# A change to a kernel

A Trainium2 kernel in raw Bass. Each change is traced through the code before it is run; then its result is given, and at the end why.

## The inputs

From the reference program:

~~~python
D_MODEL = 1024
BATCH = 1
SEQ = 256
DEPTH = 2
HEAD_DIM = 64
ATT_HEADS = D_MODEL // HEAD_DIM
ATT_WIDTH = ATT_HEADS * HEAD_DIM
ROT_DIM = HEAD_DIM // 4
ROPE_THETA = 500000.0
DILATED_PATTERNS = ((128, 1), (512, 4), (2048, 16))
MAX_REACH = 2048
Q_BLOCK = 128
SSM_WIDTH = D_MODEL // 2
SSM_GROUP = 16
SSM_GROUPS = SSM_WIDTH // SSM_GROUP
SSM_STATE = 64
POOL_WIDTH = 2 * D_MODEL
POOL_WINDOWS = (2, 4, 8, 16)
POOL_GROUP = POOL_WIDTH // len(POOL_WINDOWS)
EVEN_IN = 4 * ATT_WIDTH + 2 * SSM_WIDTH
EVEN_OUT = ATT_WIDTH + SSM_WIDTH
ODD_IN = 2 * POOL_WIDTH
N_EVEN = (DEPTH + 1) // 2
N_ODD = DEPTH // 2
RMS_EPS = 1e-6
RET_HEAD_DIM = 128
RET_WIDTH = D_MODEL // 2
RET_HEADS = RET_WIDTH // RET_HEAD_DIM
HGRN_HEAD_DIM = 128
HGRN_WIDTH = D_MODEL - RET_WIDTH
HGRN_HEADS = HGRN_WIDTH // HGRN_HEAD_DIM
MIX_WIDTH = RET_WIDTH + HGRN_WIDTH
IN_WIDTHS = [RET_WIDTH] * 4 + [HGRN_WIDTH] * 5
IN_COLS = sum(IN_WIDTHS)
RET_CHUNK = 128
HGRN_CHUNK = 64
ROPE_BASE = 10000.0
def setup_inputs(seed=0):
    out = dict(first_inputs(seed))
    for name, value in second_inputs(seed + 1).items():
        if name != "x":
            out[name + "_2"] = value
    return out
def setup_inputs(seed=0):
    import zlib
    import numpy as np
    out = dict(_drawn_inputs(seed))
    spreads = {}
    factors = {'ssm_a_re': 8.0,
     'ssm_glu_b': 5.917,
     'norm1_g_2': 2.822,
     'ret_norm_g_2': 6.363,
     'hgrn_norm_g_2': 6.573,
     'lower_bounds_2': 8.0,
     'norm2_g_2': 4.292,
     'final_norm_g_2': 2.832}
    for name, (base, spread) in spreads.items():
        noise = np.random.default_rng([zlib.crc32(name.encode()), seed]).standard_normal(out[name].shape)
        drawn = base * np.exp(spread * noise) if base else spread * noise
        out[name] = __import__('jax').numpy.asarray(drawn.astype(out[name].dtype))
    for name, factor in factors.items():
        out[name] = (out[name] * factor).astype(out[name].dtype)
    return out
~~~

## The kernel

This version passes the check below. Parts that the changes do not touch are left out, as marked.

~~~python
from contextlib import ExitStack
import math
from itertools import product
import numpy as np
import concourse.bass as bass
from concourse import mybir
F32 = mybir.dt.float32
F32R = mybir.dt.float32r
U8 = mybir.dt.uint8
ALU = mybir.AluOpType
ACT = mybir.ActivationFunctionType
X = mybir.AxisListType.X
P = 128
S = 256
D = 1024
NT = S // P
# ... lines 17 to 25 left out
RH, RD = 4, 128
LEVELS = 8
NE, CAP, FF = 16, 32, 1024
# ... lines 29 to 33 left out
ONCE, HALVED = WHEEL, WHEEL + 1
# ... lines 35 to 66 left out
    mult = (d <= 128).astype(float) + ((d % 4 == 0) & (d <= 512)) + ((d % 16 == 0) & (d <= 2048))
# ... lines 68 to 107 left out
        self.eng, self.sem, self.n = eng, sem, 0
# ... lines 109 to 116 left out
def build(nc, a, out):
    with ExitStack() as ctx:
        def sb(name, shape, dt=F32):
            return ctx.enter_context(nc.sbuf_tensor(name, shape, dt))
        def sem(name):
            return ctx.enter_context(nc.semaphore(name))
# ... lines 123 to 125 left out
        with ExitStack() as names:
            ring, xs, board = [names.enter_context(nc.sbuf_tensor(n, shape, F32)) for n, shape in shared]
# ... lines 128 to 132 left out
        row = row_half[:, 0:D]
# ... lines 134 to 136 left out
        ssq = sb("ssq", [P, NT])
        std = sb("std", [P, NT])
        rstd = sb("rstd", [P, NT])
        DP = [ctx.enter_context(nc.psum_tensor(f"dense{i}", [P, 2, 512], F32)) for i in range(2)]
        WB = [ctx.enter_context(nc.psum_tensor(f"bank{i}", [P, 512], F32)) for i in range(4)]
# ... lines 142 to 178 left out
        rtmp = sb("rtmp", [P, 512])
# ... lines 180 to 183 left out
        eps = sb("eps", [P, 1])
# ... lines 185 to 236 left out
        at = [0]
# ... lines 238 to 250 left out
        wselT = next_area("p (i s) -> p i s", i=NT, s=P)
        sgate = next_area("p (n) -> p n", n=256)
        hid = next_area("p (m b) -> p m b", m=P, b=2)
        hidT = next_area("p (b c) -> p b c", b=2, c=P)
        ye = next_area("p (n) -> p n", n=256)
# ... lines 256 to 263 left out
        stat = sb("stat", [P, 8, 8])
# ... lines 265 to 284 left out
        FIRST2, OUT2, MOE = [], [], []
# ... lines 286 to 296 left out
        unit_done = sem("unit_done")
# ... lines 298 to 331 left out
        def slot_mem(s):
            return ring[:, s, :] if s < RING else board[:, EXTRA_AT + (s - RING) * SLOT:EXTRA_AT + (s - RING + 1) * SLOT]
# ... lines 334 to 353 left out
        row_in = sem("row_in")
        act_own, dve_own, pool_own = sem("act_own"), sem("dve_own"), sem("pool_own")
        x_ready = sem("x_ready")
        x_half = sem("x_half")
        std_ready = sem("std_ready")
# ... lines 359 to 442 left out
        ge_ps = sem("ge_ps")
        ge_sb = sem("ge_sb")
        xe_ps = sem("xe_ps")
        xe_sb = sem("xe_sb")
        gt_sb = sem("gt_sb")
        sg_sb = sem("sg_sb")
        hid_sb = sem("hid_sb")
# ... lines 450 to 460 stand in the diff
        mix_sb = sem("mix_sb")
        LV = 3 + 2 * (LEVELS - 1)
        PICKED = range(1, LEVELS - 2)
        PLAIN = [0, LEVELS - 2, LEVELS - 1, LEVELS]
        LP = 2 * len(PLAIN)
        block = ctx.enter_context(nc.Block())
        @block.sync
        def _(sp):
            sp.dma_start(vec[:], a["vectors"]).then_inc(vec_in, 16)
            for i in range(NT):
                sp.dma_start(x[:, i, :], a["x"][0][i * P:(i + 1) * P, :]).then_inc(x_in[i], 16)
            sp.dma_start(con[:, 0:P], a["constants"][:, 0:P]).then_inc(small_in, 16)
            src, _, _ = units[0]
            for k, landed_half in ((0, first_half), (4, landed[slot_no[0]])):
                sp.dma_start(slot_of(0)[:, k:k + 4], src[:, k:k + 4]).then_inc(landed_half, 16)
            def load(u):
                src, k, n = units[u]
                if free_at(place[u]):
                    sp.wait_ge(unit_done, free_at(place[u]))
                sp.dma_start(slot_of(u), src).then_inc(landed[slot_no[u]], 16)
            load(1)
            sp.dma_start(con[:, P:NCON], a["constants"][:, P:NCON]).then_inc(rest_in, 16)
            for u in range(2, FIRST2[0]):
                load(u)
            for l in range(2):
# ... lines 486 to 488 left out
                down = a["w_down_2"][l].rearrange("e (z p r) n -> e p z r n", z=2, r=4)
                def load_moe(e, j, turn=None):
                    u = MOE[l] + j
                    s = slot_no[u]
                    if turn is not None:
                        sp.wait_ge(unit_done, turn * (6 * TURN_E) + (u - WHEEL + 1))
                    elif j > HALVED:
                        sp.wait_ge(unit_done, u - (WHEEL if j - HALVED > WHEEL else WHEEL + 2) + 1)
                    elif s >= RING:
                        if s == RING:
                            sp.wait_ge(gm_sb, 4 * (l + 1))
                        sp.wait_ge(*((unit_done, OUT2[l] + 1), (rp_ps, RH * (l + 1)), (ho_ps, l + 1), (lg_ps, l + 1))[s - RING])
                    else:
                        sp.wait_ge(unit_done, free_at(place[u]))
                    j = j % 6
                    if j < 4:
                        src = halves[j % 2][bass.ds(e, 1), :, 4 * (j // 2):4 * (j // 2) + 4, :]
# ... lines 506 to 513 stand in the diff
                        src = down[bass.ds(e, 1), :, j - 4, :, :].rearrange("o p r n -> (o p) r n")
                        dst = slot_mem(s).rearrange("p (r n) -> p r n", r=4)
                    sp.dma_start(dst, src).then_inc(landed[s], 16)
                def load_half(n, last_use):
                    sp.wait_ge(*last_use)
                    src = down[HALVED // 6, :, 0, 2 * n:2 * n + 2, :].rearrange("p b n -> p (b n)")
                    sp.dma_start(half_mem[n], src).then_inc(half_in[n], 16)
                load_moe(0, 2)
                for u in range(OUT2[l], MOE[l]):
# ... lines 523 to 525 left out
                for j in range(6 * (HEAD_E + TURN_E)):
                    if j not in (2, 3, HALVED):
                        load_moe(j // 6, j)
                    if j == ONCE:
                        load_half(1, (lg_exp, 2 * (l + 1)))
                with sp.Fori(1, TURNS) as turn:
                    for j in range(6 * HEAD_E, 6 * (HEAD_E + TURN_E)):
# ... lines 533 to 542 stand in the diff
        def _(gp):
            own = Chain(gp, pool_own)
            g = nc.gpsimd
            g.memset(rtmp[:, 0:P], 0.0).then_inc(still_set, 1)
            gp.wait_ge(x_in[0], 16)
            gp.dma_start(b_rows, a["ssm_b"].rearrange("p (c f n) -> p c f n", c=4, f=2)).then_inc(bmat_in, 16)
            lo, hi = VEC["ssm_d"]
            for i in range(SL):
                gp.dma_start(skip[32 * i:32 * i + 32, :].rearrange("p (j c) -> p j c", j=4),
                             a["vectors"][:, lo:hi].rearrange("(j m) c -> m j c", j=4)).then_inc(skip_in, 16)
            gp.wait_ge(xt_ps, 4)
            gp.wait_ge(landed[slot_no[1]], 16)
            gp.dma_start(cmat, a["ssm_c"].rearrange("p (f t m) -> p f t m", f=2, t=SSM_TILES)).then_inc(cmat_in, 16)
            gp.wait_ge(rest_in, 16)
            for w, t in enumerate((q_tok, k_tok)):
                gp.wait_ge(dense_out, 3 + 2 * w)
                hv = t.rearrange("p i (h c) -> p i h c", c=HD)
                for i in range(NT):
# ... lines 561 to 563 left out
                    t4 = [rtmp[:, n * P:(n + 1) * P].rearrange("p (h c) -> p h c", c=8) for n in range(4)]
# ... lines 565 to 569 left out
                    g.tensor_tensor(x2, t4[2], t4[3], ALU.add).then_inc(rope_done, 1)
                    gp.wait_ge(rope_done, 4 * w + 2 * i + 2)
            for n in range(HEADS // 2):
                gp.wait_ge(summed, n + 1)
# ... lines 574 to 577 left out
                if n == 3:
                    gp.wait_ge(ssm_done, 1)
                    gp.dma_start(row[:], a["post_norm"][0:1, :].partition_broadcast(P)).then_inc(row_in, 16)
                    own.link(g.tensor_copy(gs_hi, gsT))
                    g.tensor_tensor(gs_lo, gsT, gs_hi.bitcast(F32), ALU.subtract).then_inc(gs_lo_done, 1)
            gp.wait_ge(pv_done, HEADS // 2)
            gp.dma_start(poolm, a["pool_mat"]).then_inc(pool_in, 16)
            gp.wait_ge(x_ready, 2)
            gp.dma_start(row[:], a["post_norm"][1:2, :].partition_broadcast(P)).then_inc(row_in, 16)
            gp.wait_ge(x_ready, 4)
            n_rot = 0
            for l in range(2):
                for w, t in enumerate((rq_tok, rk_tok)):
                    gp.wait_ge(dense_out, 26 + 11 * l + (1, 8)[w])
                    hv = t.rearrange("p i (h c) -> p i h c", c=RD)
                    for i in range(NT):
# ... lines 594 to 596 left out
                        t4 = [row[:, n * 256:(n + 1) * 256].rearrange("p (h c) -> p h c", c=64) for n in range(4)]
# ... lines 598 to 602 left out
                        g.tensor_tensor(x2, t4[2], t4[3], ALU.add).then_inc(rot_done, 1)
                        n_rot += 2
                        gp.wait_ge(rot_done, n_rot)
                gp.wait_ge(sel_ready, l + 1)
                with gp.Fori(0, NE) as e:
                    gp.wait_ge(csel_sb, e + (NE * l + 1))
                    gp.wait_ge(gt_ps, e + ((NE + 1) * l + 1))
                    for i in range(NT):
                        g.tensor_tensor(wsel[:, i], csel[:, i:i + 1, :].to_broadcast([P, 4, CAP]),
                                        aff[:, i, bass.ds(e, 1)].unsqueeze(2).to_broadcast([P, 4, CAP]),
                                        ALU.mult).then_inc(wsel_sb, 1)
# ... lines 614 to 619 stand in the diff
            s = nc.scalar
            def load_sqrt():
                own.link(s.activation(warm[:], eps[:], ACT.Sqrt))
            def rms(i, src):
                own.link(s.activation(xs[:, i, :], src, ACT.Square, accum_out=ssq[:, i:i + 1]))
                s.activation(std[:, i:i + 1], ssq[:, i:i + 1], ACT.Sqrt, scale=1.0 / D, bias=eps[:]).then_inc(std_ready, 1)
            def norm_between(last, k):
                load_sqrt()
                at = 2 * (k - 1)
                dense_rms = lambda i: rms_halves(i, DP[i], (half_ps, at + i + 1), (tile0_ps, k) if i == 0 else (unit_done, last + 1))
                sum_rms = lambda i: rms_halves(i, x[:, i, :].rearrange("p (b n) -> p b n", b=2), (sum_half, at + i + 1),
                                               (x_ready, at + i + 1))
# ... lines 632 to 639 left out
            def rms_halves(i, of, first, second):
                act.wait_ge(*first)
                own.link(s.activation(xs[:, i, 0:512], of[:, 0, :], ACT.Square, accum_out=stat[:, 7, 0:1]))
                own.go(s.activation(stat[:, 7, 1:2], stat[:, 7, 0:1], ACT.Identity, scale=1.0 / D, bias=eps[:]))
                act.wait_ge(*second)
                own.link(s.activation(xs[:, i, 512:1024], of[:, 1, :], ACT.Square, accum_out=ssq[:, i:i + 1]))
                s.activation(std[:, i:i + 1], ssq[:, i:i + 1], ACT.Sqrt, scale=1.0 / D, bias=stat[:, 7, 1:2]).then_inc(std_ready, 1)
            def gain_high(i, at):
                for half in range(2):
                    c = slice(4 * half, 4 * half + 4)
                    act.wait_ge(gained, 2 * (at + i) + half + 1)
                    s.activation(xT_r[:, c, i * P:(i + 1) * P], xs[:].rearrange("p i (c s) -> p c i s", c=DC)[:, c, i, :],
                                 ACT.Copy).then_inc(gain_hi, 1)
            def tok_out(u, dst, lo, scale=1.0, d=None):
                act.wait_ge(unit_done, u + 1)
                s.activation(dst[:, :, lo:lo + 512], DP[u % 2 if d is None else d][:], ACT.Copy, scale=scale).then_inc(dense_out, 1)
            def t_out(u, dst, c0, func=ACT.Copy, d=None):
                act.wait_ge(unit_done, u + 1)
# ... lines 658 to 673 left out
            s.activation(small[:, 8:10, :], small[:, 8:10, :], ACT.Sin, scale=TURN).then_inc(tiny, 1)
            act.wait_ge(xT_ready, 4)
            s.activation(x0_hi, xT[:], ACT.Copy).then_inc(x_hi_done, 1)
            for k in range(2):
                act.wait_ge(bmat_ps, 1)
                s.activation(bmat[:, 8 * k:8 * k + 8].rearrange("p t f m -> p (t f m)"), WB[k][:], ACT.Copy).then_inc(bmat_sb, 1)
            def sincos(c):
                act.wait_ge(frac_ready, 2)
                angle = cs[:, :, 4 * SB * c:4 * SB * (c + 1)]
                s.activation(angle, angle, ACT.Sin, scale=TURN).then_inc(cs_ready, 1)
            def blocks_in(j):
                act.wait_ge(u_ps, 1)
                s.activation(u_blocks.rearrange("p (c j) b -> p j c b", j=4)[:, j],
                             WB[j][:, 0:S].rearrange("p (c b) -> p c b", c=4), ACT.Copy).then_inc(u_sb, 1)
            def bpow_transposed(k):
                act.wait_ge(bt_ps, k + 1)
                both = bass.AP(tensor=cs.tensor, offset=B_AT + 2 * k * P, ap=[[BOARD, P], [2048, 2], [P, 2], [1, P]])
                s.activation(both, WB[2 + k % 2][:].rearrange("p (f t n) -> p f t n", f=2, t=2), ACT.Copy).then_inc(bt_sb, 1)
# ... lines 692 to 695 left out
            def tokens_out(i):
                act.wait_ge(yt_ps, 1)
                s.activation(yg.rearrange("p c (b i) -> p i c b", i=SL)[:, i],
                             WB[i][:, 0:S].rearrange("p (c b) -> p c b", c=4), ACT.Copy).then_inc(yg_ready, 1)
            def exps(n):
                for h in (2 * n, 2 * n + 1):
                    act.wait_ge(sc_max, 2 * h + 2)
                    e = esc[n % 2][:, h % 2]
                    s.activation(e[:, 0:1, :], e[:, 0:1, :], ACT.Exp, scale=-1.0, bias=nmax[:, h, 0:1],
                                 accum_out=esum[:, h, 0:1]).then_inc(sc_exp, 1)
                    s.activation(e[:, 1:3, :], e[:, 1:3, :], ACT.Exp, scale=-1.0, bias=nmax[:, h, 1:2],
                                 accum_out=esum[:, h, 1:2]).then_inc(sc_exp, 1)
            def high_part(u):
                act.wait_ge(landed[slot_no[u]], 16 * count_in[u])
                if high_place[u] > place[u] and free_at(high_place[u]):
                    act.wait_ge(unit_done, free_at(high_place[u]))
                s.activation(slot_of(u, True)[0], slot_of(u), ACT.Copy).then_inc(hi_done, 1)
            def high_half(u, half):
                if half == 0:
                    act.wait_ge(landed[slot_no[u]], 16 * count_in[u])
                    act.wait_ge(unit_done, free_at(high_place[u]))
                k = slice(4 * half, 4 * half + 4)
                s.activation(slot_of(u, True)[0][:, k], slot_of(u)[:, k], ACT.Copy).then_inc((hi_half, hi_done)[half], 1)
# ... lines 719 to 722 left out
            act.wait_ge(unit_done, 1)
            s.activation(u_steps, DP[0][:].rearrange("p z (c b i) -> p (z c) i b", c=2, i=SL), ACT.Copy).then_inc(dense_out, 1)
# ... lines 725 to 750 left out
            for b in range(8):
                act.wait_ge(qk_ps, b + 1)
                dst = (qT if b < 4 else kT)[:, 2 * (b % 4):2 * (b % 4) + 2, :]
                s.activation(dst, WB[b % 4][:].rearrange("p (c s) -> p c s", c=2), ACT.Copy).then_inc(qk_sb, 1)
                if b == 4:
                    s.activation(yg_hi, yg, ACT.Copy).then_inc(yg_hi_done, 1)
# ... lines 757 to 762 left out
            act.wait_ge(unit_done, 9)
            for c in range(4):
                s.activation(sg[:, c, :], DP[0][:, c // 2, (c % 2) * S:(c % 2 + 1) * S], ACT.Sigmoid,
                             bias=vc("glu_b", c)).then_inc(dense_out, 1)
# ... lines 767 to 779 left out
            def pool_high(g):
                act.wait_ge(mixed, g + 1)
                s.activation(mix_hi[:, 4 * g:4 * g + 4, :], u_rows[g % 2][:, :, PAD:PAD + S], ACT.Copy).then_inc(mix_sb, 1)
# ... lines 783 to 785 left out
            for b in range(2):
                act.wait_ge(mix_ps, b + 1)
                s.activation(mix_hi[:, 12 + 2 * b:14 + 2 * b, :], WB[b][:].rearrange("p (c s) -> p c s", c=2),
                             ACT.Copy).then_inc(mix_sb, 1)
# ... lines 790 to 806 left out
            for g, more in enumerate(((24, 25), (26,), (27,), ())):
# ... lines 808 to 810 left out
                s.activation(g_hi[:, 4 * g:4 * g + 4, :], gT[:, 4 * g:4 * g + 4, :], ACT.Copy).then_inc(g_hi_done, 1)
# ... lines 812 to 828 left out
            s.activation(lbt[:, 2, :], lbt[:, 0, :], ACT.Sigmoid, scale=-1.0).then_inc(lb_sig, 1)
            for l in range(2):
                u = FIRST2[l]
                if l:
                    high_part(u + 1)
                    for i in range(NT):
                        for half in range(2):
                            c = slice(4 * half, 4 * half + 4)
                            act.wait_ge(full_ready, 2 * i + half + 1)
                            s.activation(xT_r[:, c, i * P:(i + 1) * P], xs[:].rearrange("p i (c s) -> p c i s", c=DC)[:, c, i, :],
                                         ACT.Copy).then_inc(full_hi, 1)
# ... lines 840 to 843 left out
                for d in range(2):
                    high_part(u + 4 + d)
                    act.wait_ge(unit_done, u + d + 3)
                    z = DP[d][:].rearrange("p b (c s) -> p (b c) s", c=2)
                    s.activation(decays[:, 1 - d], z, ACT.Sigmoid).then_inc(dense_out, 1)
                    s.activation(k2[:, d], z, ACT.Sigmoid, scale=-1.0).then_inc(dense_out, 1)
                def mixed_keys(n):
# ... lines 851 to 855 left out
                    s.activation(kmix[n % 2].rearrange("p (m r n) -> p m r n", r=2, n=half),
                                 bass.AP(tensor=q2.tensor, offset=K2_AT, ap=dims), ACT.Copy).then_inc(km_ready, 1)
                def plain(n):
# ... lines 859 to 861 left out
                    for tl in range(NT):
                        src = WB[2 * (n % 2) + tl][:].rearrange("p (h t) -> p h t", h=RH)
                        if n in (0, LEVELS):
                            s.activation((cross if n else pairs)[:, tl], src, ACT.Copy).then_inc(lv_plain, 1)
                            continue
                        half = 1 << (n - 1)
                        for at in range(0, P, half):
                            rows, other = slice(at, at + half), slice(at ^ half, (at ^ half) + half)
# ... lines 870 to 888 left out
                for j in range(NT):
                    own.link(s.activation(rtmp[:], WB[2 + j][:], ACT.Square, scale=RD ** -0.5,
                                          accum_out=stat[:, 0, j:j + 1]))
                s.activation(stat[:, 1, 0:2], stat[:, 0, 0:2], ACT.Sqrt, scale=1.0 / 512, bias=eps[:]).then_inc(head_std, 1)
                tok_out(u + 6, rv_tok, 0, d=0)
                for w, t in enumerate((rqT, rkT)):
                    act.wait_ge(rt_ps, 2 * l + w + 1)
                    for b in range(2):
                        s.activation(t[:, 2 * b:2 * b + 2, :], WB[b][:].rearrange("p (c s) -> p c s", c=2),
                                     ACT.Copy).then_inc(rt_sb, 1)
# ... lines 899 to 903 left out
                for j in range(NT):
                    for h in range(RH):
                        own.link(s.activation(rtmp[:, 0:P], WB[2 + j][:, h * P:(h + 1) * P], ACT.Square,
                                              accum_out=stat[:, 2, 4 * j + h:4 * j + h + 1]))
                t_out(u + 8, rgT, 0, ACT.Silu, d=0)
                s.activation(stat[:, 3, :], stat[:, 2, :], ACT.Sqrt, scale=1.0 / RD, bias=eps[:]).then_inc(head_std, 1)
                load_sqrt()
                for i in range(NT):
                    act.wait_ge(x_ready, 5 + 6 * l + i)
                    rms(i, x[:, i, :])
                own.link(s.activation(warm[:], eps[:], ACT.Exp))
                act.wait_ge(lg_max, l + 1)
                for i in range(NT):
                    s.activation(affe[:, i, :], WB[0][:, NE * i:NE * i + NE], ACT.Exp, scale=rstd[:, i:i + 1],
                                 bias=stat[:, 5, i:i + 1], accum_out=stat[:, 6, i:i + 1]).then_inc(lg_exp, 1)
                with act.Fori(0, NE) as e:
                    act.wait_ge(unit_done, e * 6 + (MOE[l] + 4))
                    s.activation(sgate, WB[0][:, 0:256], ACT.Silu).then_inc(sg_sb, 1)
                    act.wait_ge(gt_ps, e + ((NE + 1) * l + 2))
                    s.activation(wselT, WB[1][:, 256:512].rearrange("p (i s) -> p i s", i=NT), ACT.Copy).then_inc(gt_sb, 1)
# ... lines 924 to 932 stand in the diff
            v = nc.vector
            tt, ts, stt = v.tensor_tensor, v.tensor_scalar, v.scalar_tensor_tensor
            v.memset(eps[:], EPS).then_inc(eps_set, 1)
            count = {"std": 0, "xt": 0, "hi": 0}
            def inverse(i):
# ... lines 938 to 945 stand in the diff
            def gain_out(i, name):
                for half in range(2):
                    count["xt"] += 1
                    dve.wait_ge(xt_ps, count["xt"])
                    g = vc(name)[:, 4 * half:4 * half + 4].unsqueeze(2).to_broadcast([P, 4, P])
                    tt(xT[:, 4 * half:4 * half + 4, i * P:(i + 1) * P],
                       WB[2 * i + half][:].rearrange("p (c s) -> p c s", c=4), g, ALU.mult).then_inc(xT_ready, 1)
            def gain_rows(i, name):
                for half in range(2):
                    count["xt"] += 1
                    dve.wait_ge(xt_ps, count["xt"])
                    c = slice(4 * half, 4 * half + 4)
                    tt(xs[:].rearrange("p i (c s) -> p c i s", c=DC)[:, c, i, :],
                       WB[2 * i + half][:].rearrange("p (c s) -> p c s", c=4),
                       vc(name)[:, c].unsqueeze(2).to_broadcast([P, 4, P]), ALU.mult).then_inc(gained, 1)
            def gain_low(i, low):
                for half in range(2):
                    count["hi"] += 1
                    dve.wait_ge(gain_hi, count["hi"])
                    c = slice(4 * half, 4 * half + 4)
                    tt(low[:, c, i, :], xs[:].rearrange("p i (c s) -> p c i s", c=DC)[:, c, i, :],
                       xT_r[:, c, i * P:(i + 1) * P].bitcast(F32), ALU.subtract).then_inc(xT_ready, 1)
            def add_rows(i, k):
                inverse(i)
                for b in range(2):
                    half = slice(512 * b, 512 * b + 512)
                    ins = stt(xs[:, i, half], DP[i][:, b, :], rstd[:, i:i + 1], row[:, half], ALU.mult, ALU.mult)
# ... lines 973 to 977 left out
                    tt(x[:, i, half], x[:, i, half], xs[:, i, half], ALU.add).then_inc((sum_half, x_ready)[b], 1)
            def norm_between(name):
                dve.wait_ge(row_in, 16)
                add_rows(0, 1)
                dve.wait_ge(x_ready, 1)
# ... lines 983 to 987 left out
                dve.wait_ge(x_ready, 2)
# ... lines 989 to 1033 left out
            def states(c):
# ... lines 1035 to 1056 left out
                tt(st[:, 1, :], by_cos[:, 1, :], by_sin[:, 0, :], ALU.add).then_inc(state_ready, 1)
# ... lines 1058 to 1081 left out
            v.memset(stat[:, 7, 0:1], 0.0).then_inc(bpow_ready, 1)
# ... lines 1083 to 1106 left out
            v.memset(stat[:, 7, 0:1], 0.0).then_inc(cpow_ready, 1)
            def whole_block(t):
# ... lines 1109 to 1111 left out
                stt(within[t], ident, skip[:, 4 * (t % 4) + t // 4:4 * (t % 4) + t // 4 + 1], WB[2 + t // 4 % 2][:, P * (t % 4):P * (t % 4) + P], ALU.mult,
                    ALU.add).then_inc(within_sb, 1)
# ... lines 1114 to 1157 left out
            def largest(n):
                dve.wait_ge(sc_ps, n + 1)
                e = esc[n % 2]
                for h in range(2):
                    v.tensor_tensor_reduce(e[:, h, 0, :], WB[h][:, 0:P], am[:, 0:P], -1.0, -MASKED,
                                           ALU.add, ALU.min, nmax[:, 2 * n + h, 0:1]).then_inc(sc_max, 1)
# ... lines 1164 to 1166 left out
            def invert(n):
                dve.wait_ge(sc_exp, 4 * n + 4)
                v.reciprocal(erec[:, 2 * n:2 * n + 2, :], esum[:, 2 * n:2 * n + 2, :]).then_inc(summed, 1)
# ... lines 1170 to 1206 left out
            def pool(g):
# ... lines 1208 to 1210 left out
                src = u_g
                for k in range(g + 1):
                    dst = sums[k % 2]
                    own.link(tt(dst[:, :, here], src[:, :, here], src[:, :, PAD - (1 << k):PAD + S - (1 << k)], ALU.add))
                    src = dst
                first = src[:, :, PAD:PAD + 8]
                own.link(tt(first, first, cn("pool_fix")[:, 8 * g:8 * g + 8].unsqueeze(1).to_broadcast([P, 4, 8]), ALU.mult))
                stt(u_g[:, :, here], src[:, :, here], 1.0 / w, u_g[:, :, here], ALU.mult, ALU.subtract).then_inc(mixed, 1)
# ... lines 1219 to 1247 left out
            for g, more in enumerate(((24, 25), (), (26,), ())):
                for u in more:
                    low_part(u)
                dve.wait_ge(unit_done, 23 + g)
# ... lines 1252 to 1260 left out
            dve.wait_ge(row_in, 32)
            for i in range(NT):
# ... lines 1263 to 1265 left out
                dve.wait_ge(x_ready, 3 + i)
# ... lines 1267 to 1278 left out
            for l in range(2):
# ... lines 1280 to 1283 left out
                for d in range(2):
# ... lines 1285 to 1292 left out
                    if d == 1:
                        tt(kdiag, k2[:, 0], k2[:, 1], ALU.add).then_inc(lv_ready, 1)
# ... lines 1295 to 1297 left out
                def pick(n):
                    dve.wait_ge(lv_ps, 9 * l + n + 1)
                    for tl in range(NT):
                        src = WB[2 * (n % 2) + tl][:].rearrange("p (h t) -> p h t", h=RH)
                        m = masks[:, n:n + 1, :].to_broadcast([P, RH, P])
                        v.copy_predicated(pairs[:, tl], m, src).then_inc(lv_sb, 1)
# ... lines 1304 to 1368 left out
                for j in range(NT):
                    tt(mix[:, j, 0:512].rearrange("p (h n) -> p h n", h=RH), WB[2 + j][:].rearrange("p (h n) -> p h n", h=RH),
                       stat[:, 3, 4 * j:4 * j + 4].unsqueeze(2).to_broadcast([P, RH, P]), ALU.mult).then_inc(mix_tok, 1)
# ... lines 1372 to 1374 left out
                def add_half(i, b):
                    half = slice(512 * b, 512 * b + 512)
                    tt(x[:, i, half], x[:, i, half], DP[i][:, b, :], ALU.add).then_inc((x_half, x_ready)[b], 1)
# ... lines 1378 to 1385 left out
                dve.wait_ge(unit_done, MOE[l])
# ... lines 1387 to 1391 left out
                stt(stat[:, 5, 0:2], stat[:, 4, 0:2], -1.0, rstd[:], ALU.mult, ALU.mult).then_inc(lg_max, 1)
                dve.wait_ge(lg_exp, 2 * (l + 1))
                own.link(v.reciprocal(stat[:, 6, 2:4], stat[:, 6, 0:2]))
                tt(aff, affe, stat[:, 6, 2:4].unsqueeze(2).to_broadcast([P, NT, NE]), ALU.mult).then_inc(aff_sb, 1)
# ... lines 1396 to 1408 left out
                tt(cselr, csel, rstd[:].unsqueeze(2).to_broadcast([P, NT, CAP]), ALU.mult).then_inc(csel_sb, 1)
# ... lines 1410 to 1421 left out
                def expert_out(e):
                    dve.wait_ge(unit_done, e * 6 + (MOE[l] + 6))
                    v.tensor_copy(ye, WB[3][:, 0:256]).then_inc(ye_sb, 1)
                def choose(e):
                    dve.wait_ge(wsel_sb, e * 2 + 2 * NE * l)
                    for i in range(NT):
                        stt(cselr[:, i, :], cn("slots"), slot[:, i, bass.ds(e, 1)], rstd[:, i:i + 1].to_broadcast([P, CAP]),
# ... lines 1429 to 1435 left out
                with dve.Fori(0, NE - 2) as e:
                    hidden(e)
                    chosen_rows(e + 1)
                    expert_out(e)
                    expert_input(e + 1)
                    choose(e + 2)
                hidden(NE - 2)
                chosen_rows(NE - 1)
# ... lines 1444 to 1461 stand in the diff
                            c = slice(4 * half, 4 * half + 4)
                            tt(rows_of(c, i), WB[2 * i + half][:].rearrange("p (c s) -> p c s", c=4),
                               vc("n1_1")[:, c].unsqueeze(2).to_broadcast([P, 4, P]), ALU.mult).then_inc(full_ready, 1)
                    low_part(FIRST2[1] + 1)
                    dve.wait_ge(full_ready, 4)
                    for i in range(NT):
                        for half in range(2):
                            c = slice(4 * half, 4 * half + 4)
# ... lines 1470 to 1484 stand in the diff
            def arrived(u):
                if u in SPLIT:
                    pe.wait_ge(lo_done, vector_lows(u))
                else:
                    pe.wait_ge(landed[slot_no[u]], 16 * count_in[u])
            def ahead(slots, n):
# ... lines 1491 to 1493 left out
            def products(o, x_parts, y_parts, start, stop):
                mm(o, x_parts[0], y_parts[0], start=start, stop=False)
                mm(o, x_parts[0], y_parts[1], start=False, stop=False)
                return mm(o, x_parts[1], y_parts[0], start=False, stop=stop)
            def busy(o, rounds, w=ident):
                for _ in range(rounds):
                    mm(o[:, 0:P], w, w, start=True, stop=True)
            def token_unit(u, act_T, d, slots=()):
# ... lines 1502 to 1504 left out
                for i in range(NT):
                    for k in range(nk):
# ... lines 1507 to 1511 left out
                        else:
                            last = mm(d[:, i, :], act_T[:, k, i, :], w[:, k, :], start=k == 0, stop=k == nk - 1)
                last.then_inc(unit_done, 1)
            def opening_unit(u, low, d, hi_at):
                w = slot_of(u, True)
                arrived(u)
                for i in range(NT):
                    busy(d[:, i, :], ((5, 7), (0, 4))[hi_at // 4][i])
                    rows = slice(i * P, (i + 1) * P)
# ... lines 1521 to 1531 left out
                last.then_inc(unit_done, 1)
            def t_unit(u, act_T, d, slots=()):
# ... lines 1534 to 1547 left out
                last.then_inc(unit_done, 1)
            def rows_unit(u, act_T, first, last_unit, slots=(), late=(), tiles=(0, 1), halfway=None, done=True):
# ... lines 1550 to 1570 left out
                if done:
                    last.then_inc(unit_done, 1)
            count = {"xs": 0, "xT": 0, "full": 0}
            def transpose_x(i):
                transpose_rows(xs, i)
            def transpose_rows(rows, i):
                for half in range(2):
                    if rows is xs:
                        count["xs"] += 1
                        pe.wait_ge(xs_ready, count["xs"])
# ... lines 1581 to 1584 left out
            def tile_in_xT():
                count["xT"] += 2
                pe.wait_ge(xT_ready, count["xT"])
# ... lines 1588 to 1648 left out
            def outputs(c):
# ... lines 1650 to 1655 left out
                for t in tiles_of(c):
                    o, at = WB[2 + c % 2][:, SB * (t % 4):SB * (t % 4) + SB], SB * (t % 4)
                    mm(o, within[t], u_blocks[:, t, :], start=True, stop=False, skip_group_check=True)
                    for f in range(2):
                        last = mm(o[:, 1:SB], cpow[f][:, t, :], state[c % 2][:, f, at:at + SB - 1], start=False, stop=f == 1,
                                  skip_group_check=True)
# ... lines 1662 to 1672 left out
            def qk_transposes(b):
                src = q_tok if b < 4 else k_tok
# ... lines 1675 to 1702 left out
            def values(n):
                pe.wait_ge(et_sb, 2 * n + 2)
                for i, j, k, start, stop in ((0, 0, 0, True, True), (1, 0, 1, True, False), (1, 1, 2, False, True)):
                    for h in range(2):
                        r, at = slice(64 * h, 64 * h + 64), (2 * n + h) * HD
                        last = mm(WB[2 + i][r, 3 * P:4 * P], v_tok[:, j, at:at + HD], escT[:, h, k, :], start=start, stop=stop,
                                  skip_group_check=True)
# ... lines 1710 to 1791 left out
            for l in range(2):
                u, DO = FIRST2[l], 26 + 11 * l
                def full_rows():
                    count["full"] += 2
                    pe.wait_ge(full_ready, count["full"])
                def full_half():
                    count["full"] += 1
                    pe.wait_ge(full_ready, count["full"])
# ... lines 1800 to 1873 left out
                def rows_half(i, half):
                    pe.wait_ge((x_half, x_ready)[half], ((1 + 2 * l, 5 + 6 * l)[half]) + i)
# ... lines 1876 to 1881 left out
                def logits(i, half):
                    count["xT"] += 1
                    pe.wait_ge(xT_ready, count["xT"])
# ... lines 1885 to 1930 left out
                yb = [DP[r // 2][:, r % 2, :] for r in range(4)]
                def zero(rounds):
                    for _ in range(rounds):
                        for r in range(4):
                            last = mm(yb[r], zeros[:, 0:P], zeros, start=True, stop=True)
# ... lines 1936 to 1946 left out
                def gather(e):
                    pe.wait_ge(csel_sb, e + (NE * l + 1))
                    for i in range(NT):
                        for q in range(4):
                            last = mm(WB[3][32 * q:32 * q + 32, 256:512].rearrange("p (b m) -> p b m", b=2), cselr[:, i, :],
                                      x[:, i, :].rearrange("p (m q b) -> p q b m", q=4, b=2)[:, q], start=i == 0,
                                      stop=i == 1, skip_group_check=True)
                    last.then_inc(ge_ps, 1)
                def gathered(e):
                    pe.wait_ge(ge_sb, e + (NE * l + 1))
# ... lines 1957 to 1962 stand in the diff
                        s = slot_no[MOE[l] + j0 + j]
                        had = 16 * count_in[MOE[l] + j0 + j]
                        pe.wait_ge(landed[s], had if turn is None else turn * (16 * (6 * TURN_E // WHEEL)) + had)
                        return slot_mem(s)
                    pe.wait_ge(xe_sb, one)
                    for j in range(4):
                        w = in_place(j)
                        for k in range(4):
                            for q in range(4):
                                o = WB[0][32 * q:32 * q + 32, 256 * (j % 2):256 * (j % 2) + 256]
                                cols = w[:, k * D + FF // 2 * (q // 2):k * D + FF // 2 * (q // 2) + FF // 2]
                                last = mm(o.rearrange("p (m b) -> p m b", b=2), xeT[:, 4 * (j // 2) + k, :],
                                          cols.rearrange("p (m r b) -> p r m b", r=2, b=2)[:, q % 2],
                                          start=j == 0 and k == 0, stop=j >= 2 and k == 3, skip_group_check=True)
                        last.then_inc(unit_done, 1)
                    if more:
                        gather(e + 1)
                    pe.wait_ge(wsel_sb, e * 2 + (2 * NE * l + 2))
                    for i in range(NT):
                        last = tr(WB[1][:, 256 + i * P:256 + (i + 1) * P], wsel[:, i].rearrange("p q c -> p (q c)"), ident)
                    last.then_inc(gt_ps, 1)
                    pe.wait_ge(hid_sb, one)
                    for b in range(2):
                        last = tr(WB[2][:, b * P:(b + 1) * P], hid[:, :, b], ident)
                    last.then_inc(ht_ps, 1)
# ... lines 1988 to 1994 stand in the diff
                            for b in range(2):
# ... lines 1996 to 2003 stand in the diff
                                              (half_mem[qq] if halves else w)[:, at:at + 256], start=q == 0 and b == 0, stop=q == 3 and b == 1,
# ... lines 2005 to 2020 stand in the diff
                    expert(e, 6 * e)
                with pe.Fori(0, TURNS) as turn:
                    for r in range(HEAD_E, HEAD_E + TURN_E):
                        expert(turn * TURN_E + r, 6 * r, turn)
                for e in range(HEAD_E + TURN_E * TURNS, NE):
                    expert(e, 6 * e, more=e + 1 < NE)
_WEIGHTS = ["x", "post_norm", "even_w_in", "ssm_glu_w", "even_w_out", "odd_w_in", "pool_w", "odd_w_out", "w_in_2",
            "w_out_2", "w_router_2", "w_gate_2", "w_up_2", "w_down_2", "final_norm_g_2"]
def layout(inputs):
    g = {k: np.asarray(v) for k, v in inputs.items()}
    cols = lambda v: v.reshape(-1, P).T
    states = lambda v: v.reshape(SSM_TILES, P).T
    n2p = lambda v: v.reshape(P, DC)
    parts = {"pre0": cols(g["pre_norm"][0]), "pre1": cols(g["pre_norm"][1]),
             "pscale": cols(g["pool_scale"][0]), "glu_b": cols(g["ssm_glu_b"][0]), "ssm_d": cols(g["ssm_d"][0]),
             "lb0": cols(g["lower_bounds_2"][0]), "lb1": cols(g["lower_bounds_2"][1]),
             "a_re": states(g["ssm_a_re"][0]), "a_im": states(g["ssm_a_im"][0]),
             "log_dt": states(np.repeat(g["ssm_log_dt"][0], SSM_N))}
    for l in range(2):
        parts[f"n1_{l}"] = cols(g["norm1_g_2"][l])
        parts[f"n2_{l}"] = cols(g["norm2_g_2"][l])
        parts[f"n2p_{l}"] = n2p(g["norm2_g_2"][l])
        parts[f"ret_{l}"] = cols(g["ret_norm_g_2"][l])
        parts[f"hgrn_{l}"] = cols(g["hgrn_norm_g_2"][l])
# ... lines 2045 to 2070 left out
~~~

## The check

Each version is built for the chip and then run in the instruction-level simulator with its race detector on. The run must end, and the outputs must be finite and agree with the reference within bounds. A version can fail by a data race, a semaphore race, a deadlock, NaN or inf, wrong values, a read of memory that it has not written, or a refusal by the build. The simulator fills memory that was never written with NaN and refuses most reads of bytes that still belong to an earlier tile.

## Change 1, to the kernel above

~~~diff
--- before.py
+++ after.py
@@ -450,11 +450,17 @@
         ht_ps = sem("ht_ps")
         ht_sb = sem("ht_sb")
         ye_sb = sem("ye_sb")
-        sc_y = sem("sc_y")
         final_done = sem("final_done")
         half_in = [sem(f"half_in{n}") for n in range(2)]
         tail_in = [sem(f"tail_in{n}") for n in range(3)]
-        sc_first = sem("sc_first")
+        down_cols = sem("down_cols")
+        ye_cols = sem("ye_cols")
+        sc_cols = sem("sc_cols")
+        col_squares = sem("col_squares")
+        ssq_ready = sem("ssq_ready")
+        inverse_ready = sem("inverse_ready")
+        row_products = sem("row_products")
+        final_scaled = sem("final_scaled")
         mix_ps = sem("mix_ps")
         sums_clear = sem("sums_clear")
         mixed = sem("mixed")
@@ -506,8 +512,8 @@
                         src, dst = src.rearrange("o p k n -> (o p) k n"), slot_mem(s).rearrange("p (k n) -> p k n", k=4)
                     elif turn is None and e == NE - 1 and j == 5:
                         for n in range(4):
-                            src = down[e, :, 1, n, :]
-                            dst = slot_mem(s)[:, n * FF:(n + 1) * FF]
+                            src = down[e, :, 1, :, 256 * n:256 * n + 256]
+                            dst = slot_mem(s).rearrange("p (r n) -> p r n", r=4)[:, :, 256 * n:256 * n + 256]
                             sp.dma_start(dst, src).then_inc(tail_in[n - 1] if n else landed[s], 16)
                         return
                     else:
@@ -533,10 +539,10 @@
                         load_moe(turn * TURN_E + j // 6, j, turn)
                 for j in range(6 * (HEAD_E + TURN_E * TURNS), 6 * NE):
                     load_moe(j // 6, j)
-            for i in range(NT):
-                for b in range(2):
+            for b in range(2):
+                for i, scaled in ((1, final_scaled), (0, final_done)):
                     half = slice(512 * b, 512 * b + 512)
-                    sp.wait_ge(final_done, 2 * i + b + 1)
+                    sp.wait_ge(scaled, b + 1)
                     sp.dma_start(out[i * P:(i + 1) * P, half], xs[:, i, half]).then_inc(out_sent, 16)
             sp.wait_ge(out_sent, 16 * 2 * NT)
         @block.gpsimd
@@ -614,6 +620,11 @@
             gp.wait_ge(rot_done, n_rot)
             gp.wait_ge(unit_done, MOE[1] + HALVED + 1)
             gp.dma_start(row[:], a["final_norm_g_2"].rearrange("(o n) -> o n", o=1).partition_broadcast(P)).then_inc(row_in, 16)
+            gp.wait_ge(row_in, 48)
+            for r in range(4):
+                gp.wait_ge(x_ready, 12 + r + 1)
+                cols = slice(256 * r, 256 * r + 256)
+                g.tensor_tensor(xs[:, 1, cols], x[:, 1, cols], row[:, cols], ALU.mult).then_inc(row_products, 1)
         @block.scalar
         def _(act):
             own = Chain(act, act_own)
@@ -924,9 +935,20 @@
                     act.wait_ge(ht_ps, e + (NE * l + 1))
                     s.activation(hidT, WB[2][:, 0:256].rearrange("p (b c) -> p b c", b=2), ACT.Copy).then_inc(ht_sb, 1)
                 load_sqrt()
-                for i in range(NT):
-                    at = 6 + 6 * l + 2 * i
-                    rms_halves(i, x[:, i, :].rearrange("p (b n) -> p b n", b=2), (x_ready, at + 1), (x_ready, at + 2))
+                for r in range(4):
+                    act.wait_ge(x_ready, 6 + 6 * l + r + 1)
+                    if r:
+                        act.wait_ge(col_squares, 8 * l + 2 * r)
+                    for i in range(NT):
+                        s.activation(rtmp[:, 256 * i:256 * i + 256], x[:, i, 256 * r:256 * r + 256], ACT.Square,
+                                     accum_out=stat[:, 2, 4 * i + r:4 * i + r + 1]).then_inc(col_squares, 1)
+                act.wait_ge(ssq_ready, l + 1)
+                s.activation(std[:], ssq[:], ACT.Sqrt, scale=1.0 / D, bias=eps[:]).then_inc(std_ready, 1)
+            act.wait_ge(row_products, 4)
+            act.wait_ge(inverse_ready, 2)
+            for b in range(2):
+                half = slice(512 * b, 512 * b + 512)
+                s.activation(xs[:, 1, half], xs[:, 1, half], ACT.Copy, scale=rstd[:, 1:2]).then_inc(final_scaled, 1)
         @block.vector
         def _(dve):
             own = Chain(dve, dve_own)
@@ -938,8 +960,9 @@
                 count["std"] += 1
                 dve.wait_ge(std_ready, count["std"])
                 own.link(v.reciprocal(rstd[:, i:i + 1], std[:, i:i + 1]))
-            def normalise(i):
-                inverse(i)
+            def normalise(i, inverted=False):
+                if not inverted:
+                    inverse(i)
                 for b in range(2):
                     half = slice(512 * b, 512 * b + 512)
                     ts(xs[:, i, half], x[:, i, half], rstd[:, i:i + 1], None, ALU.mult).then_inc(xs_ready, 1)
@@ -1444,18 +1467,31 @@
                 expert_out(NE - 2)
                 expert_input(NE - 1)
                 hidden(NE - 1)
-                expert_out(NE - 1)
-                for i in range(NT):
-                    for b in range(2):
-                        dve.wait_ge(*((sc_y, NE * (l + 1)) if i + b else (sc_first, l + 1)))
-                        tt(x[:, i, 512 * b:512 * b + 512].rearrange("p (r n) -> p r n", r=2),
-                           x[:, i, 512 * b:512 * b + 512].rearrange("p (r n) -> p r n", r=2),
-                           DP[b][:, :, 256 * i:256 * i + 256], ALU.add).then_inc(x_ready, 1)
+                def last_rows(r):
+                    dve.wait_ge(*((unit_done, MOE[l] + 6 * NE) if r == 3 else (down_cols, 3 * l + r + 1)))
+                    rows = slice(32 * r, 32 * r + 32)
+                    v.tensor_copy(ye[rows, :], WB[3][rows, 0:256]).then_inc(ye_cols, 1)
+                def add_columns(r):
+                    dve.wait_ge(sc_cols, 4 * l + r + 1)
+                    cols = slice(256 * r, 256 * r + 256)
+                    tt(x[:, :, cols], x[:, :, cols], DP[r // 2][:, r % 2, :].rearrange("p (i n) -> p i n", i=NT),
+                       ALU.add).then_inc(x_ready, 1)
+                last_rows(0)
+                for r in range(1, 4):
+                    last_rows(r)
+                    add_columns(r - 1)
+                add_columns(3)
+                dve.wait_ge(col_squares, 8 * (l + 1))
+                v.tensor_reduce(ssq[:], stat[:, 2, :].rearrange("p (i r) -> p i r", i=NT), X, ALU.add).then_inc(ssq_ready, 1)
+                count["std"] += 1
+                dve.wait_ge(std_ready, count["std"])
+                v.reciprocal(rstd[:], std[:]).then_inc(inverse_ready, 1)
+                dve.wait_ge(inverse_ready, l + 1)
+                dve.wait_ge(x_ready, 10 + 6 * l)
                 if l == 0:
                     rows_of = lambda c, i: xs[:].rearrange("p i (c s) -> p c i s", c=DC)[:, c, i, :]
                     for i in range(NT):
-                        dve.wait_ge(x_ready, 8 + 2 * i)
-                        normalise(i)
+                        normalise(i, True)
                         for half in range(2):
                             count["xt"] += 1
                             dve.wait_ge(xt_ps, count["xt"])
@@ -1470,15 +1506,10 @@
                             dve.wait_ge(full_hi, 2 * i + half + 1)
                             tt(x_lo2[:, c, i, :], rows_of(c, i), xT_r[:, c, i * P:(i + 1) * P].bitcast(F32),
                                ALU.subtract).then_inc(xT_ready, 1)
-                else:
-                    dve.wait_ge(x_ready, 16)
             dve.wait_ge(row_in, 48)
-            for i in range(NT):
-                inverse(i)
-                for b in range(2):
-                    half = slice(512 * b, 512 * b + 512)
-                    stt(xs[:, i, half], x[:, i, half], rstd[:, i:i + 1], row[:, half], ALU.mult,
-                        ALU.mult).then_inc(final_done, 1)
+            for b in range(2):
+                half = slice(512 * b, 512 * b + 512)
+                stt(xs[:, 0, half], x[:, 0, half], rstd[:, 0:1], row[:, half], ALU.mult, ALU.mult).then_inc(final_done, 1)
         @block.tensor
         def _(pe):
             mm, tr = nc.tensor.matmul, nc.tensor.transpose
@@ -1957,6 +1988,27 @@
                     for b in range(2):
                         last = tr(WB[1][:, b * P:(b + 1) * P], xe[:, b, :], ident)
                     last.then_inc(xe_ps, 1)
+                def last_columns(w):
+                    def scatter(r):
+                        pe.wait_ge(ye_cols, 4 * l + r + 1)
+                        rows = slice(32 * r, 32 * r + 32)
+                        for i in range(NT):
+                            last = mm(yb[r][:, 256 * i:256 * i + 256], wselT[rows, i, :], ye[rows, :], start=False,
+                                      stop=False, skip_group_check=True)
+                        last.then_inc(sc_cols, 1)
+                    for r in range(4):
+                        if r:
+                            pe.wait_ge(tail_in[r - 1], 16 * (l + 1))
+                        for qq in range(2):
+                            for b in range(2):
+                                at = (2 * qq + b) * FF + 256 * r
+                                q = 2 + qq
+                                last = mm(WB[3][32 * r:32 * r + 32, 0:256], hidT[:, b, 32 * q:32 * q + 32], w[:, at:at + 256],
+                                          start=False, stop=qq + b == 2, skip_group_check=True)
+                        last.then_inc(down_cols if r < 3 else unit_done, 1)
+                        if r:
+                            scatter(r - 1)
+                    scatter(3)
                 def expert(e, j0, turn=None, more=True):
                     one = e + (NE * l + 1)
                     def in_place(j):
@@ -1988,7 +2040,7 @@
                     pe.wait_ge(ht_sb, one)
                     if more:
                         pe.wait_ge(ge_sb, one + 1)
-                    for j in range(2):
+                    for j in range(2 if more else 1):
                         halves = turn is None and j0 + 4 + j == HALVED
                         w = None if halves else in_place(4 + j)
                         for qq in range(2):
@@ -1996,8 +2048,6 @@
                                 q = 2 * j + qq
                                 if halves and b == 0:
                                     pe.wait_ge(half_in[qq], 16 * (l + 1))
-                                if not more and j == 1 and qq + b > 0:
-                                    pe.wait_ge(tail_in[2 * qq + b - 1], 16 * (l + 1))
                                 for r in range(4):
                                     at = (0 if halves else qq * 2 * FF) + b * FF + 256 * r
                                     last = mm(WB[3][32 * r:32 * r + 32, 0:256], hidT[:, b, 32 * q:32 * q + 32],
@@ -2005,16 +2055,15 @@
                                               skip_group_check=True)
                         last.then_inc(unit_done, 1)
                     pe.wait_ge(gt_sb, one)
-                    if more:
-                        gathered(e + 1)
+                    if not more:
+                        last_columns(in_place(5))
+                        return
+                    gathered(e + 1)
                     pe.wait_ge(ye_sb, one)
-                    for i, r in product(range(NT), range(4)) if more else ((i, r) for r, i in product(range(4), range(NT))):
+                    for i, r in product(range(NT), range(4)):
                         rows = slice(32 * r, 32 * r + 32)
-                        last = mm(yb[r][:, 256 * i:256 * i + 256], wselT[rows, i, :], ye[rows, :], start=False,
-                                  stop=False, skip_group_check=True)
-                        if not more and (i, r) == (1, 1):
-                            last.then_inc(sc_first, 1)
-                    last.then_inc(sc_y, 1)
+                        mm(yb[r][:, 256 * i:256 * i + 256], wselT[rows, i, :], ye[rows, :], start=False,
+                           stop=False, skip_group_check=True)
                 gather(0)
                 gathered(0)
                 for e in range(HEAD_E):
~~~

### Trace

**Step 1. The hunks.**
1. Semaphores: `sc_y` and `sc_first` go; eight arrive (`down_cols`, `ye_cols`, `sc_cols`, `col_squares`, `ssq_ready`, `inverse_ready`, `row_products`, `final_scaled`).
2. SP load of unit 5 of expert 15: four column strips of 256 replace four row blocks; same slot, `landed[s]` and `tail_in[0..2]`.
3. SP output: waits on `final_scaled` for tile 1 and `final_done` for tile 0.
4. Pool: multiplies `x[:, 1]` by `row` into `xs[:, 1]`.
5. Scalar: per-strip squares into `rtmp` and `stat[:, 2]`, one Sqrt for both tiles, final scaling of `xs[:, 1]`.
6. Vector `normalise` gains `inverted`.
7. Vector tail: `expert_out(NE - 1)` and the old additions go; `last_rows`, `add_columns`, reduction and reciprocal arrive.
8. Vector final scaling: tile 0 only.
9. PE: `last_columns`; unit 5 of the last expert moves there; the common scatter is kept for other experts.

**Step 2. Split load.** Does strip n hold what PE reads after `tail_in[n-1]`? The destination is `slot_mem(s)` seen as `[p, 4, 1024]`, columns 256n to 256n+255. PE reads `at = (2 * qq + b) * FF + 256 * r`: for r=0 offsets 0, 1024, 2048, 3072; for r=3 offsets 768 to 3840. These are strip r of all four blocks. r=0 is covered by `in_place(5)` on `landed`, the others by `pe.wait_ge(tail_in[r - 1], 16 * (l + 1))`, one DMA per layer per semaphore. That agrees.

**Step 3. PE down projection.** Unit 4 runs with `range(1)`, starting the group at q=0, b=0. Unit 5 goes on with `start=False` and stops at `qq + b == 2`, which is qq=1, b=1 only. Increments of `unit_done`: four gate/up, one for unit 4, one at r=3, so six per expert as before. `down_cols` gets three per layer, matching `3 * l + r + 1` for r=0..2.

**Step 4. Banks.** Vector copies `WB[3][rows, 0:256]` of quadrant r while PE writes quadrant r+1 of that bank. The Trainium skill's PSUM page says two engines collide on the same bank and the same 32-partition quadrant, and that different quadrants may be accessed together. `add_columns(r)` reads `DP[r // 2][:, r % 2, :]`, which is `yb[r]`, while `scatter(r+1)` writes another bank. Both pairs are disjoint.

**Step 5. Overwriting `ye`.** `last_rows(0)` writes `ye` rows 0 to 31, which expert 14's scatter reads. It waits for `down_cols` 3l+1, raised by a matmul issued after that scatter; the TensorE page states that matmuls complete in program order. Covered.

**Step 6. The removed `expert_out(NE - 1)`.** It held `v.tensor_copy(ye, WB[3][:, 0:256]).then_inc(ye_sb, 1)`. What counts on those increments? PE still has `pe.wait_ge(ye_sb, one)` with `one = e + (NE * l + 1)` and NE=16.

Before, layer 0 raised `ye_sb` sixteen times: `Fori(0, NE - 2)` for e=0..13, then e=14, then e=15. Layer 1, e=0 waits for 17, which is 16 plus its own copy.

After, layer 0 raises it for e=0..13 and e=14: fifteen. The replacement `last_rows` raises `ye_cols`, not `ye_sb`. Layer 0 itself is satisfied: e=0 wants 1, e=7 wants 8, e=14 wants 15, and e=15 returns before the wait through `last_columns(in_place(5)); return`.

In layer 1, e=0, PE executes `wait_ge(ye_sb, 17)`. Vector's first trip runs `hidden(0)`, `chosen_rows(1)`, `expert_out(0)`, which brings the count to 15+1 = 16. Can Vector reach `expert_out(1)` for the seventeenth? It must first go through `hidden(1)`, which consumes expert 1's gate and up products. PE issues those in `expert(1)`, behind the blocked wait in `expert(0)`. The body of `hidden` is left out, but even without its wait, `expert_out(1)` itself says `dve.wait_ge(unit_done, e * 6 + (MOE[l] + 6))`, that is `MOE[1] + 12`, while PE has finished only `MOE[1] + 6`. No other printed line raises `ye_sb`, and the other waits in the hunk keep their base of NE per layer. PE and Vector therefore wait on each other.

**Step 7. Layer 0 up to there.** Could something fail earlier? `x_ready` stands at 6 before the tail; `add_columns` takes it to 10, matching Scalar's 7..10 and Vector's `10 + 6 * l`. `sc_cols` gets four per layer, as `4 * l + r + 1` wants. `col_squares` gets two per strip; Scalar waits 2, 4, 6 before reusing `rtmp`, and Vector waits 8 before reading `stat[:, 2, :]`, whose eight columns `4 * i + r` are all written. `ssq_ready` then releases the Sqrt, its one `std_ready` meets one `count["std"] += 1`, and `inverse_ready` orders `rstd` before `normalise(i, True)`. The `std_ready` totals stay paired. Nothing in this chain stalls or overlaps.

**Step 8. Final part.** Pool waits for `row_in` 48 and `x_ready` 13..16, and writes `xs[:, 1]`. Scalar takes all four `row_products` and `inverse_ready` 2 before scaling in place; a per-partition scale is an operand ACTIVATE takes. Vector writes only `xs[:, 0]`, and SP waits for the matching semaphore per half. Pool operands are SBUF only. These lines are ordered, though layer 1 must first get that far.

**Step 9. Weighing.** The strip pipeline, its banks and the normalisation counts hold together. The certain fault is the missing sixteenth `ye_sb` per layer: PE will need 17 at layer 1, expert 0, with only 16 attainable, on every schedule. No race was found before that point. The forecast is a hang in layer 1's first expert, with PE at `wait_ge(ye_sb, one)` and Vector held for expert 1's products.

Verdict before the run: it deadlocks (chance of passing: 3 in 100).

### Result

The version deadlocked.

~~~text
DeadlockException: Deadlock detected!
simulate(): machine quiescent with 39 timeline(s) still parked — deadlock:
  core 0 I-1534: parked on SemWait { wait: SyncWait { sync_type: semaphore, id: 110, ant_name: Some("unit_done"), wait_mode: sem_ge_reg, wait_value: None, wait_reg: Some("Activation_tmp_1531") }, receive_overhead_ns: 8 }
  core 0 I-2791: parked on SemWait { wait: SyncWait { sync_type: semaphore, id: 228, ant_name: Some("sg_sb"), wait_mode: sem_ge_reg, wait_value: None, wait_reg: Some("DVE_tmp_2788") }, receive_overhead_ns: 7 }
  core 0 I-412: parked on SemWait { wait: SyncWait { sync_type: semaphore, id: 110, ant_name: Some("unit_done"), wait_mode: sem_ge_imm, wait_value: Some(155), wait_reg: None }, receive_overhead_ns: 0 }
  core 0 I-8716: parked on SemWait { wait: SyncWait { sync_type: semaphore, id: 232, ant_name: Some("ye_sb"), wait_mode: sem_ge_imm, wait_value: Some(17), wait_reg: None }, receive_overhead_ns: 29 }
[cut]
~~~

## Trying a fix

Step 6 found it: the parked `ye_sb` wait for 17 is PE's `pe.wait_ge(ye_sb, one)` at layer 1, expert 0, with 16 attainable. The repair must count fifteen raises per layer; rebasing this sole printed wait avoids an otherwise useless increment. The message is cut.

~~~diff
--- before.py
+++ after.py
@@ -2060,5 +2060,5 @@
                         return
                     gathered(e + 1)
-                    pe.wait_ge(ye_sb, one)
+                    pe.wait_ge(ye_sb, e + ((NE - 1) * l + 1))
                     for i, r in product(range(NT), range(4)):
                         rows = slice(32 * r, 32 * r + 32)
~~~

Layer 0 still waits for 1 to 15; layer 1 now waits for 16 to 30, exactly what `expert_out` raises for experts 0 to 14. The last expert returns before this wait. The expression has the same form as `one`, so it serves the register loops. The remaining risk is the end of layer 1, hidden until now: Pool's products, Scalar's scaling and the output waits. Their printed counts agree, so a pass is likely. Chance of passing: 88 in 100.

The patched version passed the check.

The pass confirms the rebased wait. Layer 1's tail, hidden until then, now runs through Pool's products, Scalar's scaling and the output waits. It does not prove any hunk alone, and the patched version was not run on a chip. The patch cures the fault: each wait counts its own expert's copy of `ye`, with no added order. It gives up no part of the change, and no other printed line waits on `ye_sb`.

## Why change 1 failed

The rule comes from the code: a wait must name a count that its increments can reach, and must stand for the event it guards. The debugging skill page lists unsatisfiable semaphore waits as a cause of kernel hangs, so a chip would hang too (not run). In the earlier passing kernel `expert_out(NE - 1)` supplied the sixteenth increment in each layer, so a base of NE per layer was right.

The trace in hindsight. The forecast was right, and step 6 decided it.

One side remark in step 6 is false of hunk 9 as step 1 numbers it: "the other waits in the hunk keep their base of NE per layer". Of the waits in `last_columns`, the one on `ye_cols` has base `4 * l`, and those on `tail_in` use `16 * (l + 1)`, which counts 16 per DMA. The matching increments agree, so the finding stands.

Step 6 noted that the body of `hidden` is left out and rested instead on the printed `unit_done` wait. The patched version passes with the code of steps 2 to 5, 7 and 8 unchanged, which fits what those steps found, in the simulator only.

To carry over. When a change adds or removes increments of a semaphore, recount them over the whole run and test that every wait on it still names a count that can be reached and that stands for the event it guards. Where the increments repeat per layer, carry the count on into the second layer's first trip.
